# A change to a kernel

A Trainium2 kernel in raw Bass. Each change is traced through the code before it is run; then its result is given, and at the end why.

## The inputs

From the reference program:

~~~python
D_MODEL = 1024
BATCH = 1
SEQ = 512
DEPTH = 2
GRID_W = 64
CTX_LEN = 256
N_EVEN = (DEPTH + 1) // 2
N_ODD = DEPTH // 2
MLA_HEADS = 8
MLA_Q_RANK = 384
MLA_KV_RANK = 256
MLA_NOPE = 64
MLA_ROPE = 32
MLA_V = 64
MLA_QK = MLA_NOPE + MLA_ROPE
GQA_HEADS = 8
GQA_KV_HEADS = 2
GQA_DIM = 64
EVEN_SPLITS = (MLA_Q_RANK, MLA_KV_RANK, MLA_ROPE, GQA_HEADS * GQA_DIM,
               GQA_KV_HEADS * GQA_DIM, GQA_KV_HEADS * GQA_DIM)
EVEN_IN = sum(EVEN_SPLITS)
EVEN_MIX = MLA_HEADS * MLA_V + GQA_HEADS * GQA_DIM
MLSTM_HEADS = 8
MLSTM_QK = 64
MLSTM_V = 128
MLSTM_CONV = 3
MLSTM_CHUNK = 64
ODD_SPLITS = (2 * MLSTM_HEADS * MLSTM_QK, MLSTM_HEADS * MLSTM_V, MLSTM_HEADS * MLSTM_V, 4 * MLSTM_HEADS)
ODD_IN = sum(ODD_SPLITS)
D_FF = 2816
FFN_CONV = 3
Q_BLOCK = 128
ROPE_THETA = 10000.0
EPS = 1e-6
CHUNK = 64
N_A_LAYERS = DEPTH // 2
N_B_LAYERS = DEPTH - N_A_LAYERS
D_RNN = D_MODEL
N_LRU_BLOCKS = 8
LRU_BLOCK = D_RNN // N_LRU_BLOCKS
CONV_WIDTH = 4
LRU_C = 8.0
N_HEADS = 8
def setup_inputs(seed=0):
    out = dict(first_inputs(seed))
    for name, value in second_inputs(seed + 1).items():
        if name != "x":
            out[name + "_2"] = value
    return out
def setup_inputs(seed=0):
    import zlib
    import numpy as np
    out = dict(_drawn_inputs(seed))
    spreads = {}
    factors = {'norm1_g': 3.262,
     'ffn_conv_b': 7.068,
     'mla_qa_g': 8.0,
     'mla_kva_g': 7.062,
     'mla_q_g': 8.0,
     'mla_k_g': 8.0,
     'gqa_q_g': 8.0,
     'gqa_k_g': 8.0,
     'ml_conv_b': 7.579,
     'ml_out_g': 2.991,
     'ffn1_norm_2': 4.966,
     'ffn2_norm_2': 5.804,
     'mix_norm_2': 3.497,
     'rec_b_a_2': 8.0,
     'rec_b_x_2': 8.0,
     'kv_norm_2': 4.44,
     'k_norm_2': 8.0,
     'q_norm_2': 8.0,
     'lambda_q1_2': 6.787,
     'lambda_q2_2': 12.041,
     'sub_norm_2': 131.707}
    for name, (base, spread) in spreads.items():
        noise = np.random.default_rng([zlib.crc32(name.encode()), seed]).standard_normal(out[name].shape)
        drawn = base * np.exp(spread * noise) if base else spread * noise
        out[name] = __import__('jax').numpy.asarray(drawn.astype(out[name].dtype))
    for name, factor in factors.items():
        out[name] = (out[name] * factor).astype(out[name].dtype)
    return out
~~~

## The kernel

This version passes the check below. Parts that the changes do not touch are left out, as marked.

~~~python
from contextlib import ExitStack
import numpy as np
import concourse.bass as bass
from concourse import mybir
F32 = mybir.dt.float32
F32R = mybir.dt.float32r
ALU = mybir.AluOpType
ACT = mybir.ActivationFunctionType
AX = mybir.AxisListType
P = 128
D = 1024
KT = 8
NL = 512
NC = 256
NT = NC + NL
# ... lines 16 to 24 left out
    at, n = {}, 0
# ... lines 26 to 35 left out
        at[name] = (n, k)
        n += k
    return at, n
VEC_AT, NVEC = vec_columns()
# ... lines 40 to 55 left out
    at, n = {}, 0
    for name, k in CONSTS:
        at[name] = (n, k)
# ... lines 59 to 66 left out
        at = 0
# ... lines 68 to 91 left out
        self.sem, self.base = sem, 0
    def at(self, n):
        return (self.sem, self.base + n) if n > 0 else None
# ... lines 95 to 99 left out
    def wait_ge(self, token):
        if token is not None and self.seen.get(id(token[0]), 0) < token[1]:
            self.seen[id(token[0])] = token[1]
            self.engine.wait_ge(token[0], token[1])
class Banks:
    def __init__(self, ps, turns):
        self.ps, self.turns, self.turn, self.free, self.held = ps, turns, 0, [None] * 8, None
# ... lines 107 to 112 left out
    def hold(self, until):
        b = self.turn
        bank = self.take(until)
        self.held = b
        return bank
    def swap(self, b, until):
        before = self.free[b]
# ... lines 120 to 126 left out
class Kernel:
    def __init__(self, nc, scope, weights, consts):
        self.nc, self.scope, self.weights, self.consts = nc, scope, weights, consts
        self.T, self.A, self.V, self.G, self.S = nc.tensor, nc.scalar, nc.vector, nc.gpsimd, nc.sync
        self.pe, self.act, self.dve = Program(nc.tensor), Program(nc.scalar), Program(nc.vector)
        self.pool, self.sp = Program(nc.gpsimd), Program(nc.sync)
        self.events, self.spare, self.names = {}, [], 0
# ... lines 134 to 138 left out
        self.CS = self.alloc(scope, 8, 2)
        self.RS = self.alloc(scope, NT)
# ... lines 141 to 146 left out
        self.ps = scope.enter_context(nc.psum_tensor("ps", [P, 8, 512], F32))
        self.banks = Banks(self.ps, 7)
# ... lines 149 to 152 left out
    def alloc(self, scope, *shape, dt=F32):
        self.names += 1
        return scope.enter_context(self.nc.sbuf_tensor(f"t{self.names}", [P, *shape], dt))
    def alloc_pair(self, scope, *shape):
        return Pair(self.alloc(scope, *shape, dt=F32R), self.alloc(scope, *shape, dt=F32R))
    def event(self, name):
        if name not in self.events:
            self.events[name] = self.spare.pop(0) if self.spare else \
                Signal(self.scope.enter_context(self.nc.semaphore("s_" + name)))
        return self.events[name]
# ... lines 163 to 180 left out
class Stream:
# ... lines 182 to 203 left out
    def load(self, n):
        k = self.k
        k.sp.wait_ge(self.lo_done.at(n - self.ring + 1))
# ... lines 207 to 209 left out
    def split_hi(self, upto):
        k = self.k
        while self.hi_next <= min(upto, len(self.plan) - 1):
# ... lines 213 to 217 left out
            k.A.activation(self.hi[:, o, 0:f], self.raw[:, s, 0:f], ACT.Copy).then_inc(self.hi_done.sem, 1)
# ... lines 219 to 227 left out
    def operand(self, n, name, i, k=8):
        assert self.plan[n] == (name, i), (n, name, i, self.plan[n])
        self.order.append(("weight", n))
        self.k.pe.wait_ge(self.lo_done.at(n + 1))
        f, o = self.size(n), n % self.pairs
        return Pair(self.hi[:, o, 0:f].rearrange("p (k n) -> p k n", k=k),
# ... lines 234 to 243 stand in the diff
            c = g % 12
            n += 1
            if c % 2 and c // 2 in (1, 4):
                n += self.conds(g)
# ... lines 248 to 255 stand in the diff
        return self.added.at(self.when[12 * layer + 2 * part + 1])
    def load(self, a):
        k = self.k
        k.S.dma_start(self.ring[:, a, :], self.stream.source("ada0", a)).then_inc(self.landed[a].sem, 16)
    def first(self, scope):
# ... lines 261 to 267 stand in the diff
        k = self.k
        g, q = divmod(a, 4)
        w = self.ring[:, a, :].rearrange("p (k n) -> p k n", k=2)
        k.pe.wait_ge(self.landed[a].at(16))
# ... lines 272 to 285 stand in the diff
                             start=True, stop=True)
# ... lines 287 to 309 stand in the diff
    def here(self, h):
        i = h - 8 * self.FIRST
        return self.half_landed[i % self.slots].at(16 * (i // self.slots + 1))
    def load_half(self, h):
        k = self.k
        g, kt = divmod(h, 8)
        i = h - 8 * self.FIRST
        if i < self.slots:
            k.sp.wait_ge(self.chunk.at(4 * self.FIRST))
# ... lines 319 to 324 stand in the diff
        return self.ACC[g % len(self.ACC)][:, c, :]
# ... lines 326 to 332 stand in the diff
            g, kt = divmod(h, 8)
            acc, by = self.sums(g, 0), k.CS[:, kt, 0:1]
            k.dve.wait_ge(self.here(h))
            if kt == 0:
                k.dve.wait_ge(self.sums_free(g))
                ins = k.V.tensor_scalar(acc, self.slot(h), by, None, ALU.mult)
            else:
                k.dve.wait_ge(self.by_dve.at(self.dve_count[h - 1]))
                ins = k.V.scalar_tensor_tensor(out=acc, in0=self.slot(h), scalar=by, in1=acc, op0=ALU.mult, op1=ALU.add)
# ... lines 342 to 370 stand in the diff
    def pe_columns(self, step, lag):
        k = self.k
        self.due[step] = []
# ... lines 374 to 379 stand in the diff
            k.pe.wait_ge(before)
            k.pe.wait_ge(self.by_dve.at(self.dve_count[8 * g + 7]))
            k.pe.wait_ge(self.by_pool.at(self.pool_count[8 * g + 7]))
            for c in range(self.conds(g)):
                for q in range(4):
                    ins = k.T.matmul(b[:, 4 * c + q:4 * c + q + 1], self.sums(g, c)[:, 128 * q:128 * q + 128],
                                     k.ones[:, 0:1], start=True, stop=True)
            ins.then_inc(self.cols.sem, 1)
    def dve_bias(self, g):
        k = self.k
# ... lines 390 to 396 stand in the diff
        k.dve.wait_ge(self.cols.at(g + 1))
        k.V.tensor_tensor(k.MOD[:, layer, 4 * c:4 * c + 4, 0:n], src,
                          k.VEC[:, o:o + 4].unsqueeze(2).broadcast_to([P, 4, n]), ALU.add).then_inc(self.added.sem, 1)
        part = c // 2
        if c % 2 and part in (1, 4):
            which = 0 if part == 1 else 1
            o = VEC_AT[("norm1_g", "norm2_g")[which]][0] + 8 * layer
            k.dve.wait_ge(self.added.at(self.when[g] - n))
            for cond in range(n):
                k.V.scalar_tensor_tensor(out=k.GS[:, layer, which, :, cond],
                                         in0=k.MOD[:, layer, 8 * part:8 * part + 8, cond], scalar=1.0,
                                         in1=k.VEC[:, o:o + 8], op0=ALU.add, op1=ALU.mult).then_inc(self.added.sem, 1)
def dense(k, out, w, h, kts, ready=None):
    for i, kt in enumerate(kts):
# ... lines 411 to 414 left out
        k.T.matmul(out, wh, hh, start=(i == 0), stop=False)
        k.T.matmul(out, wh, hl, start=False, stop=False)
        ins = k.T.matmul(out, wl, hh, start=False, stop=(i == len(kts) - 1))
    return ins
class Segment:
    def __init__(self, x, ready, n, at, pair, gain, shift=None):
        self.x, self.ready, self.n, self.at, self.pair, self.gain, self.shift = x, ready, n, at, pair, gain, shift
class Norm:
# ... lines 423 to 442 left out
    def act(self):
# ... lines 444 to 455 left out
        for si, s in enumerate(self.segs):
            for kt in range(KT):
# ... lines 458 to 460 left out
                if s.shift is None:
                    k.A.activation(s.pair.hi[:, kt, :], v, ACT.Copy).then_inc(self.hh.sem, 1)
                else:
                    k.A.activation(s.pair.hi[:, kt, :], v, ACT.Identity, bias=s.shift(kt)).then_inc(self.hh.sem, 1)
    def dve(self):
        k = self.k
        for i, s in enumerate(self.back):
            k.dve.wait_ge(self.sd.at(i + 1))
            k.V.reciprocal(k.RS[:, s.at:s.at + s.n], k.TMP[:, 2 + i, 0:s.n]).then_inc(self.rs.sem, 1)
# ... lines 470 to 472 left out
        at = [(s, 8 * si + kt, kt) for si, s in enumerate(self.segs) for kt in range(KT)]
        for s, e, kt in at:
# ... lines 475 to 496 left out
class Feed:
    def __init__(self, k, pair, gain, finished, summed=True):
        self.k, self.pair, self.gain, self.finished, self.summed = k, pair, gain, finished, summed
        names = ("hi", "lo", "square", "gathered", "sum", "root", "rstd")
        sems = [k.event("feed_" + n) for n in names]
        self.sem = [s.sem for s in sems]
# ... lines 503 to 505 left out
        self.ACC, self.bank = k.TMP[:, 2, :], None
    def at(self, i, n):
        return (self.sem[i], self.base[i] + n) if n > 0 else None
# ... lines 509 to 514 left out
    def act(self, m, free=()):
# ... lines 516 to 519 left out
        k.A.activation(self.pair.hi[:, m, :], k.X[:, m, :], ACT.Copy, scale=self.gain(m)).then_inc(self.sem[0], 1)
# ... lines 521 to 539 left out
    def pe_sum(self):
        k = self.k
        self.bank, before = k.banks.take(self.at(5, 1))
        k.pe.wait_ge(before)
        k.pe.wait_ge(self.gathered())
        k.T.matmul(self.bank, k.ones, self.ACC, start=True, stop=True).then_inc(self.sem[4], 1)
# ... lines 546 to 549 left out
    def dve_rstd(self):
        k = self.k
        k.dve.wait_ge(self.at(5, 1))
        k.V.reciprocal(k.RS[:, 0:NL], k.TMP[:, 3, :]).then_inc(self.sem[6], 1)
class Heads:
    def __init__(self, k, tiles, rows, ones, count, turn=None, turn_rows=None, cos=None, sin=None, loaded=()):
        self.k, self.tiles, self.rows, self.ones, self.count = k, tiles, rows, ones, count
# ... lines 557 to 579 left out
        b, before = k.banks.take(self.sd.at(t + 1))
# ... lines 581 to 585 left out
    def pe_turn(self, t):
        if t not in self.r:
            return
        k, n, rr = self.k, self.tiles[t]["n"], self.turn_rows
        b, before = k.banks.take(self.part.at(2 * self.r[t] + 1))
        self.turn_bank[t] = b
        for x in self.loaded:
            k.pe.wait_ge(x)
        k.pe.wait_ge(before)
        k.pe.wait_ge(self.sc.at(t + 1))
        k.T.matmul(b[rr, 0:n], self.turn[rr, rr], self.mid(t)[rr, :], start=True, stop=True).then_inc(self.rt.sem, 1)
    def act_square(self, t):
# ... lines 598 to 601 left out
        k.A.activation(self.a(t)[self.rows, :], tile["src"]()[self.rows, :], ACT.Square).then_inc(self.sq.sem, 1)
    def act_root(self, t):
# ... lines 604 to 607 left out
        k.A.activation(self.b(t)[self.rows, :], self.sum_bank[t][self.rows, 0:n], ACT.Sqrt,
                       bias=k.eps(EPS)[self.rows, :], scale=1.0 / self.count).then_inc(self.sd.sem, 1)
    def dve_scale(self, t):
# ... lines 611 to 615 left out
        k.V.reciprocal(b[self.rows, :], b[self.rows, :]).then_inc(self.rc.sem, 1)
        k.dve.wait_ge(self.rc.at(t + 1))
        outs = [(self.rows, self.mid(t)[self.rows, :])] if t in self.r else tile["out"]
        for rows, out in outs:
# ... lines 620 to 634 left out
        for rows, out in self.tiles[t]["out"]:
# ... lines 636 to 644 left out
def prologue(k, ada):
    with ExitStack() as scope:
# ... lines 647 to 653 left out
        def act_program():
# ... lines 655 to 658 left out
            k.A.activation(k.CS[:, :, 1], k.VEC[:, 8:16], ACT.Silu).then_inc(silu.sem, 1)
# ... lines 660 to 680 left out
def ffn(k, up, down, norm, hids, conv, scale, scale_ready=None, ada=None, following=None):
# ... lines 682 to 691 left out
    def pe_program():
        norm.pe()
        for kind, g, j, c in steps:
            if kind == "up":
# ... lines 696 to 707 left out
                if ada:
                    ada.place(c + 1, 2)
# ... lines 710 to 716 left out
            else:
                k0, k1 = GROUPS[g]
                w = st.operand(c, down, 8 * g + j, k1 - k0)
                for si, s in enumerate(segs):
# ... lines 721 to 723 left out
                    k.pe.wait_ge(before)
                    hid = hids[si]
                    dense(k, b[:, 0:s.n], w, lambda kt: hid[kt % HID], range(k0, k1), lambda kt: hl.at(ns * kt + si + 1))\
# ... lines 727 to 733 stand in the diff
        for kind, g, j, c in steps:
            if kind == "up":
                st.split_hi(c + 2)
# ... lines 737 to 749 left out
                for si, s in enumerate(segs):
                    i = ns * j + si
                    k.act.wait_ge(pr.at(i + 1))
                    k.A.activation(hids[si][j % HID][0], k.TMP[:, i % 4, 0:s.n], ACT.Copy).then_inc(hh.sem, 1)
# ... lines 754 to 759 left out
    def dve_program():
        norm.dve()
        for kind, g, j, c in steps:
            if kind == "up":
# ... lines 764 to 766 left out
                for si, s in enumerate(segs):
# ... lines 768 to 770 left out
                    k.V.scalar_tensor_tensor(out=a[:, 1:n], in0=gv[:, 0:n - 1], scalar=k.VEC[:, o + j:o + j + 1],
                                             in1=a[:, 1:n], op0=ALU.mult, op1=ALU.add).then_inc(cv.sem, 1)
                    k.dve.wait_ge(cv.at(2 * i + 1))
                    k.V.scalar_tensor_tensor(out=a[:, 0:n - 1], in0=gv[:, 1:n],
                                             scalar=k.VEC[:, o + 44 + j:o + 45 + j], in1=a[:, 0:n - 1],
                                             op0=ALU.mult, op1=ALU.add).then_inc(cv.sem, 1)
# ... lines 777 to 790 left out
            else:
# ... lines 792 to 797 left out
                for si, s in enumerate(segs):
# ... lines 799 to 801 left out
                    k.V.scalar_tensor_tensor(out=s.x[:, j, :], in0=down_bank[i][:, 0:s.n], scalar=scale(j, si),
                                             in1=s.x[:, j, :], op0=ALU.mult, op1=ALU.add).then_inc(res.sem, 1)
# ... lines 804 to 823 left out
    steps, at = [], 0
# ... lines 825 to 828 left out
        at = min(k1 + 1, FT)
# ... lines 830 to 848 left out
def half_ffn(k, up, down, spare=None, following=None):
# ... lines 850 to 852 left out
def gated_ffn(k, up, down, hid, following):
# ... lines 854 to 858 left out
    RS = k.RS[:, 0:NL]
# ... lines 860 to 887 left out
    def act_program():
        for t in arena:
            k.act.wait_ge(t)
        for kind, g, j, c in steps:
            st.split_hi(c + 2)
            if kind == "up":
# ... lines 894 to 900 left out
                k.A.activation(hid[j % HID][0], a, ACT.Copy).then_inc(hh.sem, 1)
# ... lines 902 to 905 left out
    def pool_program():
        for j in range(FT):
            a = k.TMP[:, j % 4, :]
            k.pool.wait_ge(si_.at(j + 1))
            k.G.tensor_tensor(a, a, RS, ALU.mult).then_inc(sm.sem, 1)
        if feed:
            feed.pool()
    def dve_program():
        for t in arena:
            k.dve.wait_ge(t)
        for kind, g, j, c in steps:
            st.split_lo(c + 2)
            if kind == "up":
# ... lines 919 to 924 left out
                k.V.tensor_tensor(a, gate_bank[j], RS, ALU.mult).then_inc(ga.sem, 1)
# ... lines 926 to 932 left out
            else:
# ... lines 934 to 938 left out
                k.V.scalar_tensor_tensor(out=k.X[:, j, :], in0=down_bank[i], scalar=0.5, in1=k.X[:, j, :], op0=ALU.mult,
                                         op1=ALU.add).then_inc(res.sem, 1)
# ... lines 941 to 1005 left out
class TokenRows:
# ... lines 1007 to 1009 left out
        self.step, self.done, self.kept = k.event("rows_step"), k.event("rows_done"), k.event("rows_kept")
# ... lines 1011 to 1038 left out
    def act(self, between=None):
        k, nb = self.k, self.nb
        for c in range(2):
            for q in range(4):
# ... lines 1043 to 1045 left out
                if q == 3:
                    k.act.wait_ge(self.scale_ready)
                    for bi in range(nb):
# ... lines 1049 to 1053 left out
                        k.A.activation(dst, src, ACT.Copy, scale=self.scale(bi)).then_inc(self.kept.sem, 1)
# ... lines 1055 to 1066 left out
class Units:
# ... lines 1068 to 1070 left out
        self.ready, self.values_ready, self.free, self.result, self.after = ready, values_ready, free, result, after
# ... lines 1072 to 1077 left out
        self.before = {}
# ... lines 1079 to 1087 left out
        before = [k.banks.swap(b, None) for b in range(8)]
# ... lines 1089 to 1099 left out
    def pe_scores(self, i):
# ... lines 1101 to 1103 left out
        if nk <= 512:
            k.T.matmul(k.ps[:, s, 0:nk], u["q"], u["k"][:, 0:nk], start=True, stop=True).then_inc(self.sc.sem, 1)
# ... lines 1106 to 1110 left out
    def pe_turn(self, i):
        k, nb = self.k, self.units[i]["nk"] // 128
        k.pe.wait_ge(self.ex.at(i + 1))
        if self.causal:
            k.pe.wait_ge(self.zero.at(i + 1))
        k.pe.wait_ge(self.ea.at(i))
        k.pe.wait_ge(self.ed.at(self.wide[i]))
        for c in range(nb):
            ins = k.T.transpose(k.ps[:, 4 + c // 3, (c % 3) * 128:(c % 3) * 128 + 128],
                                self.p(i)[:, c * 128:(c + 1) * 128], k.ident)
        ins.then_inc(self.tn.sem, 1)
# ... lines 1122 to 1146 left out
    def act_keep(self, i):
# ... lines 1148 to 1150 left out
        k.A.activation(self.o(i)[:, 0:nk], k.ps[:, 4, 0:nk], ACT.Copy).then_inc(self.ea.sem, 1)
# ... lines 1152 to 1167 left out
    def pool_program(self):
        k = self.k
        for t in self.free:
            k.pool.wait_ge(t)
        for i, u in enumerate(self.units):
            k.pool.wait_ge(self.tn.at(i - len(self.probs) + 1))
            k.G.memset(self.p(i)[0:64, u["nk"] - 64:u["nk"]], 0.0).then_inc(self.zero.sem, 1)
    def dve_program(self):
# ... lines 1176 to 1178 left out
        for i in range(n + 3):
# ... lines 1180 to 1183 left out
            if 0 <= i - 3 < n:
                k.dve.wait_ge(self.pv.at(i - 3 + 1))
                k.dve.wait_ge(self.rc.at(i - 3 + 1))
                self.result(i - 3, k.ps[:, 6 + (i - 3) % 2, :], self.small(i - 3)).then_inc(self.fin.sem, 1)
    def dve_keep(self, i):
        k, nk, m = self.k, self.units[i]["nk"], self.small(i)
        if nk > 384:
            k.dve.wait_ge(self.tn.at(i + 1))
            k.dve.wait_ge(self.pv.at(i - len(self.turned) + 1))
            k.V.tensor_copy(self.o(i)[:, 384:nk], k.ps[:, 5, 0:nk - 384]).then_inc(self.ed.sem, 1)
        k.dve.wait_ge(self.ex.at(i + 1))
        k.V.reciprocal(m[:, 3:4], m[:, 2:3]).then_inc(self.rc.sem, 1)
    def dve_max(self, i):
# ... lines 1197 to 1199 left out
        if self.causal:
            k.V.tensor_reduce(m[0:64, 0:1], k.ps[0:64, s, 0:nk - 64], AX.X, ALU.max)
            k.V.tensor_reduce(m[64:128, 0:1], k.ps[64:128, s, 0:nk], AX.X, ALU.max).then_inc(self.mx.sem, 1)
        elif nk <= 512:
            k.V.tensor_reduce(m[:, 0:1], k.ps[:, s, 0:nk], AX.X, ALU.max).then_inc(self.mx.sem, 1)
        else:
            k.V.tensor_reduce(m[:, 0:1], k.ps[:, s:s + 2, 0:nk // 2], AX.XY, ALU.max).then_inc(self.mx.sem, 1)
        k.dve.wait_ge(self.mx.at(i + 1))
        k.V.tensor_scalar(m[:, 1:2], m[:, 0:1], self.units[i]["shift"], None, ALU.mult).then_inc(self.neg.sem, 1)
    def end(self):
        n = len(self.units)
        k = self.k
        last = [(0, self.ex), (2, self.ex), (4, self.ea), (6, self.fin), (7, self.fin)]
        for b, s in last:
            k.banks.free[b] = s.at(n)
        k.banks.free[1] = k.banks.free[3] = self.ex.at(n)
        k.banks.free[5] = self.ed.at(self.wide[-1])
# ... lines 1217 to 1221 left out
def even_mixer(k):
    st, ada = k.stream, k.ada
    spans = ((NC, NL), (0, NC))
    with ExitStack() as base:
# ... lines 1226 to 1232 left out
        KR, RM = MT[:, 1, 0:NT], MT[:, 0, :]
# ... lines 1234 to 1244 left out
        with ExitStack() as scope:
            H = k.alloc_pair(scope, KT, NL)
            HC = k.alloc_pair(scope, KT, NC)
            RG = k.alloc(scope, 1024)
# ... lines 1249 to 1256 left out
            for i in range(6, 11):
                for si, (off, n) in enumerate(spans):
                    cols = slice(off, off + n)
                    if i < 10:
                        out = [(slice(0, P), GR[:, i - 6, cols])]
                    else:
                        out = [(slice(64 * g, 64 * g + 64), KG[64 * r:64 * r + 64, g, cols])
# ... lines 1264 to 1267 left out
            heads = Heads(k, tiles, slice(0, P), k.bones, 64, rot_g, slice(0, P), RG[:, 0:512], RG[:, 512:1024],
                          [t_ro, t_rg])
            def pe_program():
                norm.pe()
                for i in range(11):
                    w = st.operand(c0 + i, "att_in", i)
                    for si, s in enumerate(segs):
                        t = 2 * (i - 6) + si
                        b, before = k.banks.take(kept.at(2 * i + si + 1) if i < 6 else heads.sc.at(t + 1))
                        bank[(i, si)] = b
                        k.pe.wait_ge(before)
                        dense(k, b[:, 0:s.n], w, s.pair.k, range(KT), norm.ready(si)).then_inc(pj.sem, 1)
                        if i >= 6:
# ... lines 1281 to 1288 stand in the diff
                    h, c = (HC, tb) if tb < 2 else (H, tb - 2)
                    b, before = k.banks.take(vgk.at(tb + 1))
                    bank[("v", tb)] = b
# ... lines 1292 to 1294 left out
                        k.T.matmul(b[:, 0:128], hh, w.hi[:, kt, :], start=(kt == 0), stop=False)
                        k.T.matmul(b[:, 0:128], hh, w.lo[:, kt, :], start=False, stop=False)
                        ins = k.T.matmul(b[:, 0:128], hl, w.hi[:, kt, :], start=False, stop=(kt == KT - 1))
# ... lines 1298 to 1304 stand in the diff
                for i in range(11):
                    st.split_hi(c0 + i + 2)
                    for si, (off, n) in enumerate(spans):
                        t = 2 * (i - 6) + si
                        if i < 6:
                            rows = slice(0, P) if i < 5 else slice(64, 96)
                            dst = C[:, i, off:off + n] if i < 5 else KR[rows, off:off + n]
                            k.act.wait_ge(pj.at(2 * i + si + 1))
                            k.A.activation(dst, bank[(i, si)][rows, 0:n], ACT.Copy).then_inc(kept.sem, 1)
                        else:
                            heads.act_root(t - 1)
                            heads.act_square(t)
                st.split_hi(c0 + 13)
                for tb in range(6):
                    k.act.wait_ge(vgd.at(tb + 1))
                    k.A.activation(VG[:, tb, :], bank[("v", tb)][:, 0:128], ACT.Copy).then_inc(vgk.sem, 1)
                    heads.act_root(9 + tb)
            def dve_program():
                norm.dve()
                for i in range(11):
                    st.split_lo(c0 + i + 2)
                    ada.dve_step(("in", i))
                    if i >= 6:
                        for si in range(2):
                            t = 2 * (i - 6) + si
                            heads.dve_scale(t - 1)
                            heads.dve_turn(t - 2)
                st.split_lo(c0 + 13)
# ... lines 1333 to 1339 stand in the diff
            dve_program()
            st.n += 12
            norm.end()
            t_kr, t_c = [kept.at(11), kept.at(12)], kept.at(10)
            t_v, t_heads = vgk.at(6), [heads.fin.at(5), heads.sc.at(10)]
            h_free = vgd.at(6)
            heads.end()
# ... lines 1347 to 1351 left out
        csq, csm, csd, crs, cn = (k.event("latent_" + n) for n in ("square", "sum", "root", "rstd", "normed"))
        cbank, at = [], []
# ... lines 1354 to 1356 left out
        normed = {(a, latent[j][3]): e + 1 for e, (j, a, _, _) in enumerate(at)}
# ... lines 1358 to 1380 left out
        def latent_dve():
            for e, (j, a, first, final) in enumerate(at):
                a0, a1, name, si = latent[j]
                off, n = spans[si]
                rstd = k.RS[:, NL * si:NL * si + n]
# ... lines 1386 to 1389 left out
                v = C[:, a, off:off + n]
                k.V.scalar_tensor_tensor(out=v, in0=v, scalar=k.vec(name, a - a0), in1=rstd, op0=ALU.mult, op1=ALU.mult)\
                    .then_inc(cn.sem, 1)
# ... lines 1393 to 1399 stand in the diff
            s.past(4)
        with ExitStack() as scope:
            QL = k.alloc(scope, 8, NL)
# ... lines 1403 to 1408 stand in the diff
            late = k.event("fetch_late")
            t_qb.append(late.at(16))
            for kind in range(2):
                for h in range(8):
                    for si, (off, n) in enumerate(spans):
                        t = len(tiles)
                        dst = K[0:96, h, off:off + n] if kind == 0 else (QL, QC)[si][0:96, h, :]
                        tiles.append(dict(
                            src=(lambda dst=dst: dst) if kind == 0 else (lambda t=t, n=n: bank[t][0:96, 0:n]),
                            ready=[mk.at(t + 1), kc.at(t + 1)] if kind == 0 else [mp.at(t + 1)], n=n, mid=dst,
                            out=[(slice(64, 96), dst[64:96, :])] if si == 0 else [(slice(0, 96), dst)], rope=si == 0,
                            gain=k.vec("mla_k_g" if kind == 0 else "mla_q_g")))
            heads = Heads(k, tiles, slice(0, 96), k.ones, 96, rot_m, slice(64, 96), RM[:, 0:512], RM[:, 512:1024],
                          [t_ro, t_rm])
            def weight(t):
# ... lines 1424 to 1427 left out
                c = h // 2
                o = 2048 + 576 * c if c < 3 else 0
# ... lines 1430 to 1436 stand in the diff
                    m, a0 = (64, 3) if t < 16 else (96, 0)
                    b, before = k.banks.take(mk.at(t + 1) if t < 16 else heads.sc.at(t + 1))
# ... lines 1439 to 1441 left out
                    for i, w in enumerate(ws):
                        k.pe.wait_ge(t_cn[(a0 + i, t % 2)])
                        ins = k.T.matmul(b[0:m, 0:n], w, C[:, a0 + i, off:off + n], start=(i == 0), stop=(i == len(ws) - 1))
# ... lines 1445 to 1452 stand in the diff
                    b, before = k.banks.take(vk.at(tb + 1))
                    bank[("v", tb)] = b
                    k.pe.wait_ge(before)
                    for i in range(2):
                        ins = k.T.matmul(b, C[:, 3 + i, 128 * tb:128 * tb + 128], w[:, i, :], start=(i == 0), stop=(i == 1))
# ... lines 1458 to 1463 stand in the diff
                    off, n = spans[t % 2]
                    if t == 16:
                        k.act.wait_ge(mp.at(16))
                        k.A.dma_start(UW[:, 0:576], st.source("qb", 3)).then_inc(late.sem, 16)
                    if t < 16:
                        k.act.wait_ge(mp.at(t + 1))
# ... lines 1470 to 1477 stand in the diff
                for t in t_kr + t_heads:
                    k.pool.wait_ge(t)
                k.pool.wait_ge(h_free)
                k.pool.wait_ge(ada.pool_done())
# ... lines 1482 to 1506 stand in the diff
            units = []
            for h in range(8):
                for si, nk in ((0, NT), (1, NC)):
                    for qb in range((4, 2)[si]):
                        tb = qb + (2 if si == 0 else 0)
                        units.append(dict(q=(QL, QC)[si][0:96, h, qb * 128:(qb + 1) * 128], k=K[0:96, h, 0:nk], nk=nk,
                                          v=lambda c, h=h: V[:, c, 64 * h:64 * h + 64], scale=96.0 ** -0.5, shift=-96.0 ** -0.5,
                                          dst=MT[:, tb, 64 * h:64 * h + 64]))
            for h in range(8):
                rows, g = slice(64 * (h % 2), 64 * (h % 2) + 64), h // 4
                for si, nk in ((0, NT), (1, NC)):
                    for qb in range((4, 2)[si]):
                        tb = qb + (2 if si == 0 else 0)
                        units.append(dict(q=GR[rows, h // 2, tb * 128:(tb + 1) * 128], k=KG[rows, g, 0:nk], nk=nk,
                                          v=lambda c, g=g: VG[:, c, 64 * g:64 * g + 64], scale=0.125, shift=-0.125,
                                          dst=MT[:, tb, 512 + 64 * h:576 + 64 * h]))
# ... lines 1523 to 1531 left out
        with ExitStack() as scope:
# ... lines 1533 to 1549 left out
            def act_program():
                for i, (blocks, mix, kt) in enumerate(jobs):
                    n = 128 * len(blocks)
                    k.act.wait_ge(tn.at(i + 1))
                    k.A.activation(mix.hi[:, kt, :], bank[i][:, 0:n], ACT.Copy).then_inc(hh.sem, 1)
# ... lines 1555 to 1568 left out
class RowScale:
    def __init__(self, k, HT, count, eps, summed):
        self.k, self.HT, self.count, self.eps, self.summed = k, HT, count, eps, summed
        self.root, self.rstd, self.by_act, self.by_dve = (k.event("rows_" + n) for n in ("root", "rstd", "act", "dve"))
    def tile(self, q, h):
        return self.HT[:, q, h * 128:(h + 1) * 128], self.k.SM[:, 32 + 8 * q + h:33 + 8 * q + h]
    def act(self):
        k, c = self.k, self.k.SM[:, 32:64]
        k.act.wait_ge(self.summed)
        k.A.activation(c, c, ACT.Sqrt, bias=k.eps(self.eps), scale=1.0 / self.count).then_inc(self.root.sem, 1)
        k.act.wait_ge(self.rstd.at(1))
        for q in range(4):
            for h in range(0, 8, 2):
                v, r = self.tile(q, h)
                k.A.activation(v, v, ACT.Copy, scale=r).then_inc(self.by_act.sem, 1)
    def dve(self):
# ... lines 1585 to 1588 left out
        for q in range(4):
            for h in range(1, 8, 2):
                v, r = self.tile(q, h)
                k.V.tensor_scalar(v, v, r, None, ALU.mult).then_inc(self.by_dve.sem, 1)
# ... lines 1593 to 1599 left out
def odd_mixer(k):
    st, ada = k.stream, k.ada
    spans = ((NC, NL), (0, NC))
    wo, bo = VEC_AT["ml_conv_w"][0], VEC_AT["ml_conv_b"][0]
    with ExitStack() as base:
# ... lines 1605 to 1608 left out
        G = k.alloc(base, NT)
# ... lines 1610 to 1625 left out
        with ExitStack() as scope:
            H = k.alloc_pair(scope, KT, NL)
# ... lines 1628 to 1640 left out
            rows = TokenRows(k, "ml_v", blocks, lambda c, tb: V[:, tb, 516 * c:516 * c + 516], 4)
            def qi(m, si):
                return m if m < 4 else 4 + 2 * (m - 4) + si
            def pe_program():
# ... lines 1645 to 1662 left out
                for m in range(8):
# ... lines 1664 to 1669 left out
                    if m == 0:
                        for d in range(2):
# ... lines 1672 to 1677 left out
                            cols = [G[pr, NC + 128 * q:NC + 128 * q + 128] for q in range(4)]
# ... lines 1679 to 1817 left out
            def pool_program():
                for t in k.arena:
                    k.pool.wait_ge(t)
                k.G.memset(VH[:, :, 128:129], 1.0).then_inc(v1.sem, 1)
# ... lines 1822 to 1835 left out
        with ExitStack() as scope:
            HT = k.alloc(scope, 4, 1024)
            with ExitStack() as inner:
# ... lines 1839 to 1949 left out
                def pool_program():
                    k.pool.wait_ge(t_col)
                    k.pool.wait_ge(h_free)
                    for p in range(4):
                        k.pool.wait_ge(kk.at(p + 1))
                        k.pool.wait_ge(ud.at(2 * p))
                        for d in range(2):
                            for s, c in enumerate(blocks[d]):
                                ins = k.G.tensor_tensor(
                                    KW[:, d, s, :].rearrange("p (h n) -> p h n", h=2),
                                    KB[:, c, :].rearrange("p (h n) -> p h n", h=2),
                                    COL[:, d, 8 + c, 2 * p:2 * p + 2].unsqueeze(2).broadcast_to([P, 2, 64]), ALU.mult)
                        ins.then_inc(kw.sem, 1)
# ... lines 1963 to 2079 left out
def recurrent(k, H, following):
    st = k.stream
    wo, bo, lo = (VEC_AT[n][0] for n in ("rec_conv_w_2", "rec_conv_b_2", "rec_lambda_2"))
    with ExitStack() as base:
# ... lines 2084 to 2090 left out
        z, u, v, acc = (k.SM[:, 32 + 8 * i:40 + 8 * i] for i in range(4))
        with ExitStack() as scope:
# ... lines 2093 to 2149 left out
            def pool_program():
                for m in range(8):
                    k.pool.wait_ge(gs.at(2 * m + 2))
                    k.G.tensor_tensor(BX[:, m, :], BX[:, m, :], REC[:, m, :], ALU.mult).then_inc(xb.sem, 1)
# ... lines 2154 to 2249 left out
class RopedHeads:
# ... lines 2251 to 2262 left out
        b, before = k.banks.take(self.gn.at(m + 1))
# ... lines 2264 to 2267 left out
    def pe_turn(self, m):
        k = self.k
        b, before = k.banks.take(self.u.at(m + 1))
        self.turn_bank[m] = b
        for t in self.loaded:
            k.pe.wait_ge(t)
        k.pe.wait_ge(before)
        k.pe.wait_ge(self.gn.at(m + 1))
        k.T.matmul(b, self.turn, self.QT[:, m % 3, :], start=True, stop=True).then_inc(self.rt.sem, 1)
# ... lines 2277 to 2303 left out
def shared_kv(k, KS, VS, H, HB):
    with ExitStack() as scope:
# ... lines 2306 to 2312 left out
        rows = TokenRows(k, "wv", [(H, 128 * i) for i in range(4)], lambda c, tb: VS[:, tb, 512 * c:512 * c + 512])
# ... lines 2314 to 2316 left out
        sums, before_sums = k.banks.hold(root.at(1))
# ... lines 2318 to 2357 left out
        def pool_program():
            for t in norm.arena:
                k.pool.wait_ge(t)
            k.G.memset(Z[:, :], 0.0).then_inc(made.sem, 1)
            k.pool.wait_ge(made.at(1))
            k.G.memset(Z[0:64, 14:15], 1.0).then_inc(made.sem, 1)
            k.G.memset(Z[64:128, 15:16], 1.0).then_inc(made.sem, 1)
            k.G.tensor_copy(SPREAD[0:16, :, :], k.ident[0:16, 0:16].unsqueeze(2).broadcast_to([16, 16, 64]))\
                .then_inc(made.sem, 1)
            for t in loaded:
                k.pool.wait_ge(t)
            for m in range(8):
                keys.pool(m)
# ... lines 2371 to 2395 left out
        k.banks.held = None
# ... lines 2397 to 2404 left out
def diff_attention(k, KS, VS, H, following):
    with ExitStack() as base:
# ... lines 2407 to 2410 left out
        cols = [VEC_AT[x][0] for x in ("lambda_q1_2", "lambda_q2_2", "lambda_k1_2", "lambda_k2_2")]
# ... lines 2412 to 2433 left out
        with ExitStack() as scope:
# ... lines 2435 to 2439 left out
            sums, before_sums = k.banks.hold(root.at(1))
# ... lines 2441 to 2466 left out
            def pool_program():
                for t in loaded:
                    k.pool.wait_ge(t)
                for m in range(8):
                    queries.pool(m)
# ... lines 2472 to 2541 left out
        banks = []
# ... lines 2543 to 2580 left out
    st, ada = k.stream, k.ada
# ... lines 2582 to 2597 left out
def build(nc, xT, ctxT, vecs, consts, weights, outT):
    with ExitStack() as scope:
# ... lines 2600 to 2602 left out
        k.ada = Ada(k, k.stream)
        early = scope.enter_context(ExitStack())
        prologue(k, k.ada)
        k.banks.turns = 8
# ... lines 2607 to 2626 left out
        with ExitStack() as kept:
            KS = k.alloc(kept, 8, NL)
            VS = k.alloc(kept, 4, 1024)
# ... lines 2630 to 2686 left out
        elif name in ("gqa_q_g", "gqa_k_g", "k_norm_2", "q_norm_2"):
# ... lines 2688 to 2695 left out
def _rope_axial(dim):
    rows = NL // 64
# ... lines 2698 to 2777 left out
~~~

## The check

Each version is built for the chip and then run in the instruction-level simulator with its race detector on. The run must end, and the outputs must be finite and agree with the reference within bounds. A version can fail by a data race, a semaphore race, a deadlock, NaN or inf, wrong values, a read of memory that it has not written, or a refusal by the build. The simulator fills memory that was never written with NaN and refuses most reads of bytes that still belong to an earlier tile.

## Change 1, to the kernel above

~~~diff
--- before.py
+++ after.py
@@ -234,10 +234,11 @@
                     self.lo[:, o, 0:f].rearrange("p (k n) -> p k n", k=k))
 class Ada:
     FIRST = 4
+    ROWS = (0, 1, 2, 3, 6, 7, 8, 9)
     def __init__(self, k, stream):
         self.k, self.stream = k, stream
-        self.chunk, self.rows, self.cols, self.added, self.by_dve, self.by_pool = (
-            k.event("ada_" + n) for n in ("chunk", "rows", "cols", "added", "by_dve", "by_pool"))
+        self.chunk, self.rows, self.cols, self.added, self.by_dve, self.by_pool, self.by_pe = (
+            k.event("ada_" + n) for n in ("chunk", "rows", "cols", "added", "by_dve", "by_pool", "by_pe"))
         self.bank, self.when = {}, {}
         n = 0
         for g in range(24):
@@ -248,8 +249,8 @@
             self.when[g] = n
         self.placed = self.issued = 8 * self.FIRST
         self.turned = self.FIRST
-        self.due, self.halves, self.shared = {}, {}, {}
-        self.dve_count, self.pool_count = {8 * self.FIRST - 1: 0}, {8 * self.FIRST - 1: 0}
+        self.due, self.halves = {}, {}
+        self.dve_count, self.pool_count, self.pe_count = ({8 * self.FIRST - 1: 0} for _ in range(3))
     def conds(self, g):
         return 2 if g < 12 + 4 else 1
     def ready(self, layer, part):
@@ -261,7 +262,7 @@
         k = self.k
         n = 4 * self.FIRST
         self.ring = k.alloc(scope, n, 1024)
-        self.row_tile = k.alloc(scope, NL)
+        self.row_tile, self.row_bank = k.alloc(scope, NL), k.ps[:, 7, :]
         self.landed = [k.event(f"ada_first{i}") for i in range(n)]
         self.stream.order.extend(("ada", a) for a in range(n))
     def pe_chunk(self, a):
@@ -272,14 +273,14 @@
         if q == 0:
             k.pe.wait_ge(self.rows.at(g))
         for i in range(2):
-            ins = k.T.matmul(k.ps[0:2, 7, :], k.CS[:, 2 * q + i, :], w[:, i, :], start=(q == 0 and i == 0),
+            ins = k.T.matmul(self.row_bank[0:2, :], k.CS[:, 2 * q + i, :], w[:, i, :], start=(q == 0 and i == 0),
                              stop=(q == 3 and i == 1))
         ins.then_inc(self.chunk.sem, 1)
     def pe_turn(self, g):
         k = self.k
         b, before = k.banks.take(self.added.at(self.when[g - 1] + 1 if g else 1))
         self.bank[g] = b
-        k.pe.wait_ge(self.rows.at(g + 1))
+        k.pe.wait_ge(self.rows.at(self.ROWS.index(g) + 1))
         k.pe.wait_ge(before)
         for q in range(4):
             ins = k.T.matmul(b[:, 2 * q:2 * q + 2], self.row_tile[0:2, 128 * q:128 * q + 128], k.ident[0:2, 0:2],
@@ -287,23 +288,37 @@
         ins.then_inc(self.cols.sem, 1)
     def act_rows(self, g):
         k = self.k
-        k.act.wait_ge(self.chunk.at(4 * g + 4))
+        k.act.wait_ge(self.chunk.at(4 * g + 4) if g < self.FIRST else self.by_pe.at(self.pe_count[8 * g + 7]))
         k.act.wait_ge(self.cols.at(g))
-        k.A.activation(self.row_tile[0:2, :], k.ps[0:2, 7, :], ACT.Copy).then_inc(self.rows.sem, 1)
+        k.A.activation(self.row_tile[0:2, :], self.row_bank[0:2, :], ACT.Copy).then_inc(self.rows.sem, 1)
     def beside(self, scope, slots):
         k = self.k
         self.half, self.ACC = k.alloc(scope, slots, NL), [k.alloc(scope, 2, NL)]
         self.slots, self.half_landed = slots, [k.event(f"ada_half{i}") for i in range(slots)]
     def alternate(self, scope):
         self.ACC.append(self.k.alloc(scope, 2, NL))
-    def place(self, step, n, shared=True):
+    def begin_rows(self):
+        self.row_bank, self.row_before = self.k.banks.hold(self.rows.at(len(self.ROWS)))
+        self.row_tile = self.ACC[0][:, 0, :]
+    def pe_half(self):
+        k = self.k
+        self.place(None, 1)
+        h = self.placed - 1
+        g, kt = divmod(h, 8)
+        k.pe.wait_ge(self.here(h))
+        if kt == 0:
+            k.pe.wait_ge(self.row_before)
+            k.pe.wait_ge(self.rows.at(self.ROWS.index(g)))
+        k.T.matmul(self.row_bank[0:2, :], k.CS[:, kt, :], self.slot(h), start=(kt == 0), stop=(kt == 7))\
+            .then_inc(self.by_pe.sem, 1)
+    def place(self, step, n):
         self.halves[step] = range(self.placed, min(self.placed + n, 8 * 24))
         for h in self.halves[step]:
-            conds = self.conds(h // 8)
+            rows = h // 8 in self.ROWS
             self.stream.order.append(("half", h))
-            self.shared[h] = shared
-            self.dve_count[h] = self.dve_count[h - 1] + (1 if shared else 0)
-            self.pool_count[h] = self.pool_count[h - 1] + (2 if h % 8 else 1) * (conds - 1 if shared else conds)
+            self.pe_count[h] = self.pe_count[h - 1] + (1 if rows else 0)
+            self.dve_count[h] = self.dve_count[h - 1] + (0 if rows else 1)
+            self.pool_count[h] = self.pool_count[h - 1] + (0 if rows else (2 if h % 8 else 1) * (self.conds(h // 8) - 1))
             self.placed += 1
     def slot(self, h):
         return self.half[:, (h - 8 * self.FIRST) % self.slots, :]
@@ -319,6 +334,7 @@
         else:
             k.sp.wait_ge(self.by_dve.at(self.dve_count[h - self.slots]))
             k.sp.wait_ge(self.by_pool.at(self.pool_count[h - self.slots]))
+            k.sp.wait_ge(self.by_pe.at(self.pe_count[h - self.slots]))
         src = self.stream.source(f"ada{g // 12}", 4 * (g % 12) + kt // 2).rearrange("p (k n) -> p k n", k=2)
         k.S.dma_start(self.slot(h), src[:, kt % 2, :]).then_inc(self.half_landed[i % self.slots].sem, 16)
     def sums(self, g, c):
@@ -326,7 +342,7 @@
     def sums_free(self, g):
         if g == self.FIRST:
             return self.chunk.at(4 * self.FIRST)
-        return self.cols.at(g if g == 12 else g + 1 - len(self.ACC))
+        return self.cols.at(g if g == 10 else g + 1 - len(self.ACC))
     def dve_step(self, step):
         k = self.k
         for h in self.halves.get(step, ()):
@@ -342,29 +358,22 @@
             ins.then_inc(self.by_dve.sem, 1)
         for g in self.due.get(step, ()):
             self.dve_bias(g)
-    def pool_program(self, spare=None):
+    def pool_program(self):
         k = self.k
         for h in range(self.issued, self.placed):
             g, kt = divmod(h, 8)
-            n = self.pool_count[h - 1]
-            for c in range(1 if self.shared[h] else 0, self.conds(g)):
-                acc, by = self.sums(g, c), k.CS[:, kt, c:c + 1]
-                last = c == self.conds(g) - 1
-                product = acc if kt == 0 else self.slot(h) if last else spare
-                k.pool.wait_ge(self.here(h))
-                if kt == 0:
-                    k.pool.wait_ge(self.sums_free(g))
-                elif last:
-                    k.pool.wait_ge(self.by_dve.at(self.dve_count[h]))
-                else:
-                    k.pool.wait_ge(self.by_pool.at(n))
-                k.G.tensor_scalar(product, self.slot(h), by, None, ALU.mult).then_inc(self.by_pool.sem, 1)
-                n += 1
-                if kt:
-                    k.pool.wait_ge(self.by_pool.at(n))
-                    k.pool.wait_ge(self.by_dve.at(self.dve_count[h - 1]))
-                    k.G.tensor_tensor(acc, acc, product, ALU.add).then_inc(self.by_pool.sem, 1)
-                    n += 1
+            if g in self.ROWS or self.conds(g) < 2:
+                continue
+            n, acc, by = self.pool_count[h - 1], self.sums(g, 1), k.CS[:, kt, 1:2]
+            k.pool.wait_ge(self.here(h))
+            if kt == 0:
+                k.pool.wait_ge(self.sums_free(g))
+                k.G.tensor_scalar(acc, self.slot(h), by, None, ALU.mult).then_inc(self.by_pool.sem, 1)
+            else:
+                k.pool.wait_ge(self.by_dve.at(self.dve_count[h]))
+                k.G.tensor_scalar(self.slot(h), self.slot(h), by, None, ALU.mult).then_inc(self.by_pool.sem, 1)
+                k.pool.wait_ge(self.by_pool.at(n + 1))
+                k.G.tensor_tensor(acc, acc, self.slot(h), ALU.add).then_inc(self.by_pool.sem, 1)
         self.issued = self.placed
     def pool_done(self):
         return self.by_pool.at(self.pool_count[self.issued - 1])
@@ -374,6 +383,8 @@
         while self.turned < 24 and 8 * self.turned + 8 + lag <= self.placed:
             g = self.turned
             self.turned += 1
+            if g in self.ROWS:
+                continue
             self.due[step].append(g)
             b, before = k.banks.take(self.added.at(self.when[g - 1] + 1))
             self.bank[g] = b
@@ -390,7 +401,7 @@
         layer, c = divmod(g, 12)
         n = self.conds(g)
         o = VEC_AT["ada_b"][0] + 48 * layer + 4 * c
-        if g < self.FIRST:
+        if g in self.ROWS:
             src = self.bank[g][:, 0:8].rearrange("p (m c) -> p m c", m=4)
         else:
             src = self.bank[g][:, 0:4 * n].rearrange("p (c m) -> p m c", m=4)
@@ -727,7 +738,7 @@
                         .then_inc(dd.sem, 1)
                 st.used[c] = dd.at(ns * (8 * g + j) + ns)
                 if ada:
-                    ada.place(c, 1 if g == 0 else 0)
+                    ada.place(c, 1)
                     ada.pe_columns(c, 4 if g < 2 else 0)
     def act_program():
         norm.act()
@@ -1281,8 +1292,8 @@
                             heads.pe_sum(t - 1)
                             heads.pe_turn(t - 2)
                         if si == 0:
-                            ada.place(("in", i), 2)
-                            ada.pe_columns(("in", i), 2)
+                            ada.place(("in", i), 2 if i < 8 else 0)
+                            ada.pe_columns(("in", i), 2 if i < 9 else 0)
                     st.used[c0 + i] = pj.at(2 * i + 2)
                 w = st.operand(c0 + 11, "att_in", 11)
                 for tb in range(6):
@@ -1298,7 +1309,6 @@
                     ins.then_inc(vgd.sem, 1)
                     heads.pe_sum(9 + tb)
                     heads.pe_turn(8 + tb)
-                ada.pe_columns(("in", 11), 0)
                 st.used[c0 + 11] = vgd.at(6)
             def act_program():
                 norm.act()
@@ -1333,7 +1343,6 @@
                 for tb in range(6):
                     heads.dve_scale(9 + tb)
                     heads.dve_turn(8 + tb)
-                ada.dve_step(("in", 11))
             pe_program()
             act_program()
             ada.pool_program()
@@ -1393,7 +1402,7 @@
         latent_pe()
         latent_act()
         latent_dve()
-        t_cn, t_normed = {key: cn.at(e) for key, e in normed.items()}, cn.at(len(at))
+        t_cn = {key: cn.at(e) for key, e in normed.items()}
         for s in (csq, csm, cn):
             s.past(len(at))
         for s in (csd, crs):
@@ -1403,6 +1412,7 @@
             QC = k.alloc(scope, 8, NC)
             K = k.alloc(scope, 8, NT)
             V = k.alloc(scope, 6, 512)
+            ada.begin_rows()
             mp, mk, kc, vd, vk = (k.event("mla_" + n) for n in ("done", "kept", "k_rope", "v_done", "v_kept"))
             bank = {}
             tiles = []
@@ -1430,7 +1440,6 @@
                 w = UW[:, o:o + 576].rearrange("p (h k n) -> p h k n", h=2, k=3)
                 return [w[:, h % 2, i, :] for i in range(3)], t_qb[c]
             def pe_program():
-                ada.place(("heads", 0), 42, False)
                 for t in range(32):
                     off, n = spans[t % 2]
                     ws, landed = weight(t)
@@ -1445,8 +1454,9 @@
                     ins.then_inc(mp.sem, 1)
                     heads.pe_sum(t - 1)
                     heads.pe_turn(t - 2)
-                    if t % 6 == 5:
-                        ada.pe_columns(("heads", t), 8 * (4 - t // 6))
+                    ada.pe_half()
+                    if t > 8 and t % 8 == 2:
+                        ada.pe_turn(5 + t // 8)
                 k.pe.wait_ge(t_vb)
                 w = UW[:, 1024:2048].rearrange("p (k n) -> p k n", k=2)
                 for tb in range(6):
@@ -1458,6 +1468,8 @@
                     ins.then_inc(vd.sem, 1)
                     heads.pe_sum(31 + tb)
                     heads.pe_turn(30 + tb)
+                    if tb == 2:
+                        ada.pe_turn(9)
             def act_program():
                 k.act.wait_ge(h_free)
                 for t in range(32):
@@ -1470,8 +1482,12 @@
                         k.A.activation(K[0:64, t // 2, off:off + n], bank[t][0:64, 0:n], ACT.Copy).then_inc(mk.sem, 1)
                     heads.act_root(t - 1)
                     heads.act_square(t)
+                    if t and t % 8 == 0:
+                        ada.act_rows(5 + t // 8)
                 for tb in range(6):
                     heads.act_root(31 + tb)
+                    if tb == 0:
+                        ada.act_rows(9)
                     k.act.wait_ge(vd.at(tb + 1))
                     k.A.activation(V[:, tb, :], bank[("v", tb)], ACT.Copy).then_inc(vk.sem, 1)
             def pool_program():
@@ -1482,25 +1498,25 @@
                 for t in range(16):
                     off, n = spans[t % 2]
                     k.G.tensor_copy(K[64:96, t // 2, off:off + n], KR[64:96, off:off + n]).then_inc(kc.sem, 1)
-                k.pool.wait_ge(t_normed)
-                k.pool.wait_ge(kc.at(16))
-                ada.pool_program(k.RS[:, 0:NL])
             def dve_program():
                 k.dve.wait_ge(h_free)
                 for t in range(32):
                     heads.dve_scale(t - 1)
                     heads.dve_turn(t - 2)
-                    if t % 6 == 5:
-                        ada.dve_step(("heads", t))
+                    if t > 8 and t % 8 == 3:
+                        ada.dve_bias(5 + t // 8)
                 for tb in range(6):
                     heads.dve_scale(31 + tb)
                     heads.dve_turn(30 + tb)
+                    if tb == 3:
+                        ada.dve_bias(9)
             pe_program()
             act_program()
             pool_program()
             dve_program()
             t_mla = [heads.fin.at(16), heads.sc.at(32)]
             c_free, t_vm = vd.at(6), vk.at(6)
+            k.banks.held = None
             heads.end()
             for s, n in ((mp, 32), (mk, 16), (kc, 16), (vd, 6), (vk, 6)):
                 s.past(n)
~~~

### Trace

**Step 1. Hunks in order.**
- `ROWS = (0,1,2,3,6,7,8,9)`, semaphore `by_pe` and dict `pe_count` are new; `shared` goes.
- `row_bank` names bank 7 in `first`; `pe_turn` counts `rows` by position in `ROWS`.
- `act_rows` waits on `by_pe` for g >= 4.
- `begin_rows` holds a PSUM bank and puts `row_tile` in `ACC[0][:, 0, :]`; `pe_half` is new.
- `place` counts per engine; `load_half` also waits on `by_pe`.
- `sums_free` has its special case at g == 10, formerly 12.
- `pool_program` computes only condition 1 of groups outside `ROWS`; the spare product is gone.
- `pe_columns` skips `ROWS`; `dve_bias` picks its layout by `ROWS`.
- `ffn` places one half at every down step.
- `even_mixer` places 16 halves in the projection and 32 in the head loop, formerly 22 and 42, with matching row, turn and bias calls.

**Step 2. Halves per phase.** `placed` starts at 32. `ada.place(("in", i), 2 if i < 8 else 0)` reaches 48, so groups 4 and 5 are whole. `pe_columns` takes group 4 when 8*4+8+2 = 42 <= placed, at i = 4. Group 5 needs 48 with lag 0, at i = 9. DVE still runs `ada.dve_step(("in", i))` for 9 and 10, so dropping step 11 loses no bias. The head loop then places h = 48 to 79, exactly groups 6 to 9.

**Step 3. Does the rows chain close?** Group 6 ends at PE t = 7 with `by_pe` 8. ACT at t = 8 runs `act_rows(6)`, waiting for `by_pe` 8 and `cols` 6. Groups 0 to 5 supply the latter. It raises `rows` to 5. PE at t = 8 begins group 7 and waits for `rows.at(ROWS.index(7))` = 5; its P(8), sum(7) and turn(6) are already issued, so ACT can reach the increment. At t = 10 `pe_turn(6)` waits for rows 5, and DVE at t = 11 biases group 6. At t = 16 ACT needs `by_pe` 16 and `cols` 7, both issued earlier. At t = 24 it is group 8, turned at t = 26 and biased at 27. Group 9 ends at t = 31: rows at tb = 0 (`by_pe` 32, `cols` 9), turn at tb = 2 (`rows` 8), bias at tb = 3 (`cols` 10). No cycle appears in the printed lines.

**Step 4. Is the row tile overwritten early?** `ACC[0]` condition 0 held group 5's sums. `act_rows(6)` writes after `cols.at(6)`, incremented by the matmuls that read them. Each later write waits for the previous turn through `cols.at(g)`. The row bank is read by ACT before `rows` rises, and PE overwrites it only after that count. That closes the WAR hazards.

**Step 5. Held bank.** `hold(self.rows.at(8))` leaves the final ACT read as the bank's release token, and `row_before` guards its first matmul. Clearing `held` afterwards keeps the token, which `Units` collects with `swap`. Seven banks rotate. At t = 10 the turn is the fourth take. Seven takes back is sum(7), freed by a root already reachable. For a projection at t >= 16, seven takes later lies after sum(t) has been issued, so `sc.at(t + 1)` can be met. The Trainium skill's PSUM page confines a `first_mm` clear to the written bank and quadrants, so the other groups' banks do not disturb this accumulation.

**Step 6. Operands and slots.** `CS[:, kt, :]` is [128, 2] and the half is [128, 512], giving [2, 512] in one bank: legal. `here(h)` orders the load before the matmul, and `load_half` waits for the count of h - slots on all three consumers. Pool's condition 1 product overwrites the slot only after `by_dve.at(self.dve_count[h])`, and its add waits for `n + 1`. For kt = 0 there is one increment, otherwise two, as `pool_count` says. The add needs the previous sum, ordered by the preceding slot product's count on Pool's chain: count n + 1 includes all earlier ones.

**Step 7. ACC after the heads.** Group 10 now opens the FFN. `cols.at(10)` means every turn through group 9 has read `ACC[0]`. With two ACC tiles, group 11 also waits for 10 and group 12 for 11, the column read of group 10. The point at which `alternate` is called is left out; the counts suit it being before group 10.

**Step 8. Who needs groups 10 and 11?** They form layer 0, part 5: the gate that the down step applies as `scalar=scale(j, si)`. The old counts were 32+22+42 = 96, so both were biased before the FFN. The new count enters it at 80. `ready` names `when[12 * layer + 2 * part + 1]`, here group 11. Is that bias reached before the first down residual?

Counting only the printed `ada.place` calls, the old FFN total was 96+44+8 = 148. On the same count the new one is 80+44+8G, which is again 148 if there are three hidden groups, fitting `g < 2`. With 22 hidden tiles and a first group of 8, `at = min(k1 + 1, FT)` gives nine up steps, and the printed `ada.place(c + 1, 2)` alone brings `placed` to 98. On that count the first down makes it 99.

At that down, on that count, `pe_columns(c, 4 if g < 2 else 0)` tests 8*11+8+4 = 100 <= 99, which is false. On that count, and with no earlier column call, it becomes true only at the second down, so `dve_bias(11)` would be due in DVE's second down step.

**Step 9. Consequence.** The DVE residual of the first down must wait for the gate. If it waits for `ready(0, 5)`, it waits, on that count, for an increment that DVE itself issues one step later. Engine queues run in order, so DVE would then never get there; later downs on PE cannot supply `added`, since only `dve_bias` raises it.

On that count the escape is a column call in the up branch with lag 0 or 2: 96 or 98 would then admit group 11 by the ninth up. The group sizes, that branch's call and the `scale_ready` wait are left out. On that count lag 4, matching the printed down lag, or no call at all, leaves group 11 late.

**Step 10. Weighing.** The rows path, bank, ACC reuse and counters close. The weak place is the gate moved into the FFN, on that count one or two halves short under the printed lag of 4. The most likely outcome is DVE stuck at the first down of layer 0's FFN, with considerable doubt because deciding lines are unseen.

Verdict before the run: it deadlocks (chance of passing: 46 in 100).

### Result

The version passed the check. It also gave the right result on a Trainium2 chip.

## Why change 1 passed

A near version deadlocked:

~~~text
DeadlockException: Deadlock detected!
simulate(): machine quiescent with 31 timeline(s) still parked — deadlock:
  core 0 I-11067: parked on SemWait { wait: SyncWait { sync_type: semaphore, id: 134, ant_name: Some("s_ada_half0"), wait_mode: sem_ge_imm, wait_value: Some(272), wait_reg: None }, receive_overhead_ns: 8 }
  core 0 I-1615: parked on SemWait { wait: SyncWait { sync_type: semaphore, id: 106, ant_name: Some("s_ada_rows"), wait_mode: sem_ge_imm, wait_value: Some(5), wait_reg: None }, receive_overhead_ns: 29 }
[cut]
~~~

From that version to this one:

~~~diff
--- before.py
+++ after.py
@@ -1483,9 +1483,9 @@
                     heads.act_root(t - 1)
                     heads.act_square(t)
-                    if t > 8 and t % 8 == 1:
+                    if t and t % 8 == 0:
                         ada.act_rows(5 + t // 8)
                 for tb in range(6):
                     heads.act_root(31 + tb)
-                    if tb == 1:
+                    if tb == 0:
                         ada.act_rows(9)
                     k.act.wait_ge(vd.at(tb + 1))
~~~

The tightest place is the handshake between PE and ACT in the head loop. PE runs `pe_half` for half 56 at t = 8, the first of group 7, and waits for `self.rows.at(self.ROWS.index(g))`, which is 5. Only `act_rows(6)` raises `rows` from 4 to 5. In this version ACT issues it at t = 8, under `if t and t % 8 == 0:`. From PE's head loop, the printed waits ahead of it on ACT need at most `mp.at(9)` and sum 7, and PE issues both before that half; `by_pe` 8 comes from t = 7. The same order repeats at t = 16 and 24.

The near version had `if t > 8 and t % 8 == 1:`, so `act_rows(6)` came at t = 9, behind `k.act.wait_ge(mp.at(t + 1))`, which is `mp` 10. PE raises `mp` 10 only after the half it was stuck on. The message shows `s_ada_rows` parked at 5, which fits; the parked engine is not named and is likely PE. The wait on `s_ada_half0` for 272 is likely downstream. The other moved call, tb == 1 to tb == 0, would not deadlock by itself by count (not run), since `pe_turn(9)` stands at tb == 2. The deciding rule, waits held in each engine's program order, is in the code; the message fits the cycle, and moving the call removed the deadlock.

The trace in hindsight. Steps 8 and 9 went wrong. Step 8 took "a first group of 8" and two halves per up step, from the printed `ada.place(c + 1, 2)` alone, and so `placed` of 98 at the last of nine up steps; step 9 named lag 0 or 2 in the up branch as an escape, but step 10 weighed the case as if that branch had lag 4, which is printed only for the down steps in `ada.pe_columns(c, 4 if g < 2 else 0)`, or no call. Neither the first group's size nor the up branch's other `ada.place` call and its lag is printed, yet a count of two halves per up step, where the kernel places four, was turned into a likely DVE deadlock at the first down. The run and the chip show that the gate arrives in time. The printed code offered no closed cycle there, and the trace's own total, equal to the old one, pointed to a deliberate rebalance.

Step 3 had already closed the one exact dependency, `rows` 5 at t = 8, with the right reason. It did not say how narrow the margin was: one iteration later on ACT closes a cycle. The other counts recheck: 48 and 80 halves, `ROWS.index(7)` of 5, `cols` 10 before group 10, and sum 7 as the seventh bank back.

To carry over. When work with a semaphore handshake is woven into two engines' existing loops, place each increment against the other engine's first wait for it, and list every wait that stands ahead of that increment in its own program. A cycle that needs unprinted counts should not outweigh one checked with printed ones.
